# Final normalisation and row replacement at the end of the expert loop: ordering of the scatters into the output

A Trainium2 kernel in Tile, reviewed for correctness before it was run.

## The reference

~~~python
import jax
import jax.numpy as jnp
from jax import lax
import numpy as np
D_MODEL = 1024
BATCH = 1
SEQ = 2048
DEPTH = 1
GRID_W = 64
CTX_LEN = 256
EPS = 1e-6
HGRN_HEADS = 4
HGRN_DK = 128
HGRN_DV = 128
HGRN_W = HGRN_HEADS * HGRN_DK
HGRN_VW = HGRN_HEADS * HGRN_DV
HGRN_CHUNK = 64
SGU_HEADS = 4
SGU_HEAD_DIM = 128
SGU_W = SGU_HEADS * SGU_HEAD_DIM
SGU_CHUNK = 128
ROWS_PER_CHUNK = SGU_CHUNK // GRID_W
MIX_W = HGRN_VW + SGU_W
IN_W = 3 * HGRN_W + 2 * HGRN_VW + 2 * SGU_W
SPLIT_POINTS = (HGRN_W, 2 * HGRN_W, 3 * HGRN_W, 3 * HGRN_W + HGRN_VW,
                3 * HGRN_W + 2 * HGRN_VW, 3 * HGRN_W + 2 * HGRN_VW + SGU_W)
N_GROUPS = 4
EXPERTS_PER_GROUP = 8
N_EXPERTS = N_GROUPS * EXPERTS_PER_GROUP
TOP_K = 2
D_EXPERT = 512
MOE_BLOCK = 128
kernel_name = 'hybrid_hgrn2_sgu_hmoe_dit'
def rmsnorm(x, gain):
    xf = x.astype(jnp.float32)
    y = xf * lax.rsqrt(jnp.mean(xf * xf, axis=-1, keepdims=True) + EPS)
    return (y * gain.astype(jnp.float32)).astype(x.dtype)
def modulate(h, shift, scale):
    return h * (1 + scale) + shift
def flip(t):
    return jnp.flip(t, axis=1)
def _heads(t, n_heads):
    return t.astype(jnp.float32).reshape(t.shape[0], t.shape[1], n_heads, -1)
def forget_gate(z, lb):
    zf = z.astype(jnp.float32)
    lb = lb.astype(jnp.float32)
    log_f = jnp.logaddexp(jnp.log(lb), jnp.log1p(-lb) + jax.nn.log_sigmoid(zf))
    k = (1.0 - lb) * jax.nn.sigmoid(-zf)
    return log_f, k
def split_mixer_inputs(p, lb):
    q, z_fwd, z_bwd, i, g, u, v = jnp.split(p, SPLIT_POINTS, axis=-1)
    lf_fwd, k_fwd = forget_gate(z_fwd, lb[0])
    lf_bwd, k_bwd = forget_gate(z_bwd, lb[1])
    h = HGRN_HEADS
    return (_heads(q, h), _heads(i, h), _heads(lf_fwd, h), _heads(k_fwd, h),
            _heads(lf_bwd, h), _heads(k_bwd, h), g, u, v)
def hgrn_chunk(q, k, v, log_f, s0):
    b, l = q.shape[0], q.shape[1]
    n = l // HGRN_CHUNK
    def blocks(t):
        return t.reshape(b, n, HGRN_CHUNK, t.shape[2], t.shape[3])
    q, k, v, log_f = blocks(q), blocks(k), blocks(v), blocks(log_f)
    cum = jnp.cumsum(log_f, axis=2)
    ref = cum[:, :, HGRN_CHUNK // 2 - 1][:, :, None]
    tot = cum[:, :, -1]
    scores = jnp.einsum('bnihd,bnjhd->bnhij', q * jnp.exp(cum - ref), k * jnp.exp(ref - cum))
    lower_tri = jnp.tril(jnp.ones((HGRN_CHUNK, HGRN_CHUNK), dtype=bool))
    scores = jnp.where(lower_tri, scores, 0.0)
    o_intra = jnp.einsum('bnhij,bnjhe->bnihe', scores, v)
    u = jnp.einsum('bnjhd,bnjhe->nbhde', k * jnp.exp(tot[:, :, None] - cum), v)
    decay = jnp.exp(tot).transpose(1, 0, 2, 3)
    def step(s, inp):
        d, un = inp
        return d[..., None] * s + un, s
    s_final, s_start = lax.scan(step, s0, (decay, u))
    o_inter = jnp.einsum('bnihd,nbhde->bnihe', q * jnp.exp(cum), s_start)
    return (o_intra + o_inter).reshape(b, l, q.shape[3], v.shape[4]), s_final
def hgrn_final_state(k, v, log_f):
    cum = jnp.cumsum(log_f, axis=1)
    return jnp.einsum('blhd,blhe->bhde', k * jnp.exp(cum[:, -1:] - cum), v)
def hgrn_bidirectional(q, i, lf_f, k_f, lf_b, k_b, s0_f, s0_b):
    o_f, s_f = hgrn_chunk(q, k_f, i, lf_f, s0_f)
    o_b, s_b = hgrn_chunk(flip(q), flip(k_b), flip(i), flip(lf_b), s0_b)
    return o_f + flip(o_b), s_f, s_b
def head_rmsnorm(o, gain):
    o = o * lax.rsqrt(jnp.mean(o * o, axis=-1, keepdims=True) + EPS)
    return o.reshape(o.shape[0], o.shape[1], -1) * gain.astype(jnp.float32)
def spatial_gating(u, v, gain, w_s, b_s, n_chunks):
    b = u.shape[0]
    v = rmsnorm(v, gain).reshape(b, n_chunks, SGU_CHUNK, SGU_HEADS, SGU_HEAD_DIM)
    mixed = jnp.einsum('hij,bnjhd->bnihd', w_s, v) + b_s.T[None, None, :, :, None]
    return u * mixed.reshape(u.shape)
def mixer_output(o, g, u, v, n_chunks, hgrn_gain, sgu_gain, w_s, b_s, w_o):
    hg = (head_rmsnorm(o, hgrn_gain) * jax.nn.silu(g.astype(jnp.float32))).astype(g.dtype)
    sg = spatial_gating(jax.nn.gelu(u), jax.nn.gelu(v), sgu_gain, w_s, b_s, n_chunks)
    return jnp.concatenate([hg, sg], axis=-1) @ w_o
def hier_moe(h, w_group, b_group, w_router, b_router, w_gate, w_up, w_down):
    t, d = h.shape
    logits_g = (h @ w_group).astype(jnp.float32) + b_group.astype(jnp.float32)
    p_group = jax.nn.softmax(logits_g, axis=-1)
    g_sel = jnp.argmax(logits_g, axis=-1)
    p_sel = jnp.take_along_axis(p_group, g_sel[:, None], axis=-1)
    logits_e = ((h @ w_router).astype(jnp.float32) + b_router.astype(jnp.float32))
    logits_e = logits_e.reshape(t, N_GROUPS, EXPERTS_PER_GROUP)
    logits_in = jnp.take_along_axis(logits_e, g_sel[:, None, None], axis=1)[:, 0]
    top_logits, top_idx = lax.top_k(logits_in, TOP_K)
    combine = p_sel * jax.nn.softmax(top_logits, axis=-1)
    expert = (g_sel[:, None] * EXPERTS_PER_GROUP + top_idx).reshape(-1)
    n_slots = t * TOP_K
    order = jnp.argsort(expert)
    e_sorted = expert[order]
    tok_sorted = order // TOP_K
    counts = jax.ops.segment_sum(jnp.ones((n_slots,), jnp.int32), expert, num_segments=N_EXPERTS)
    padded = (counts + MOE_BLOCK - 1) // MOE_BLOCK * MOE_BLOCK
    pad_end = jnp.cumsum(padded)
    pad_start = pad_end - padded
    start = jnp.cumsum(counts) - counts
    dest = pad_start[e_sorted] + jnp.arange(n_slots) - start[e_sorted]
    n_blocks = -(-n_slots // MOE_BLOCK) + N_EXPERTS
    buf = jnp.zeros((n_blocks * MOE_BLOCK, d), h.dtype).at[dest].set(h[tok_sorted])
    block_expert = jnp.minimum(
        jnp.searchsorted(pad_end, jnp.arange(n_blocks) * MOE_BLOCK, side='right'), N_EXPERTS - 1)
    def expert_block(args):
        xb, e = args
        return (jax.nn.silu(xb @ w_gate[e]) * (xb @ w_up[e])) @ w_down[e]
    out = lax.map(expert_block, (buf.reshape(n_blocks, MOE_BLOCK, d), block_expert))
    y_sorted = out.reshape(-1, d)[dest] * combine.reshape(-1)[order][:, None].astype(h.dtype)
    return jax.ops.segment_sum(y_sorted, tok_sorted, num_segments=t)
def setup_inputs(seed: int = 0) -> dict:
    key = jax.random.key(seed)
    ks = jax.random.split(key, 24)
    d = D_MODEL
    def nrm(k, shape, scale):
        return jax.random.normal(k, shape, jnp.float32) * scale
    return {
        'x': nrm(ks[0], (BATCH, SEQ, d), 1.0),
        'c': nrm(ks[1], (BATCH, d), 1.0),
        'ctx': nrm(ks[2], (BATCH, CTX_LEN, d), 1.0),
        'c_ctx': nrm(ks[3], (d,), 1.0),
        'norm1': 1.0 + nrm(ks[4], (DEPTH, d), 0.02),
        'norm2': 1.0 + nrm(ks[5], (DEPTH, d), 0.02),
        'w_mod': nrm(ks[6], (DEPTH, d, 6 * d), 0.5 * d ** -0.5),
        'b_mod': nrm(ks[7], (DEPTH, 6 * d), 0.02),
        'w_in': nrm(ks[8], (DEPTH, d, IN_W), d ** -0.5),
        'lb_logits': nrm(ks[9], (DEPTH, 2, HGRN_W), 0.5),
        'hgrn_norm': 1.0 + nrm(ks[10], (DEPTH, HGRN_VW), 0.02),
        'sgu_norm': 1.0 + nrm(ks[11], (DEPTH, SGU_W), 0.02),
        'sgu_w': nrm(ks[12], (DEPTH, SGU_HEADS, SGU_CHUNK, SGU_CHUNK), SGU_CHUNK ** -0.5),
        'sgu_b': 1.0 + nrm(ks[13], (DEPTH, SGU_HEADS, SGU_CHUNK), 0.02),
        'w_out': nrm(ks[14], (DEPTH, MIX_W, d), MIX_W ** -0.5),
        'w_group': nrm(ks[15], (DEPTH, d, N_GROUPS), d ** -0.5),
        'b_group': nrm(ks[16], (DEPTH, N_GROUPS), 0.01),
        'w_router': nrm(ks[17], (DEPTH, d, N_EXPERTS), d ** -0.5),
        'b_router': nrm(ks[18], (DEPTH, N_EXPERTS), 0.01),
        'w_gate': nrm(ks[19], (DEPTH, N_EXPERTS, d, D_EXPERT), d ** -0.5),
        'w_up': nrm(ks[20], (DEPTH, N_EXPERTS, d, D_EXPERT), d ** -0.5),
        'w_down': nrm(ks[21], (DEPTH, N_EXPERTS, D_EXPERT, d), D_EXPERT ** -0.5),
        'final_norm': 1.0 + nrm(ks[22], (d,), 0.02),
    }
def reference(x, c, ctx, c_ctx, norm1, norm2, w_mod, b_mod, w_in, lb_logits, hgrn_norm,
              sgu_norm, sgu_w, sgu_b, w_out, w_group, b_group, w_router, b_router,
              w_gate, w_up, w_down, final_norm):
    b, l, d = x.shape
    rows = l // GRID_W
    n_lat_chunks = rows // ROWS_PER_CHUNK
    n_ctx_chunks = ctx.shape[1] // SGU_CHUNK
    lb_cum = jnp.cumsum(jax.nn.softmax(lb_logits.astype(jnp.float32), axis=0), axis=0)
    lower_bound = jnp.maximum(lb_cum - lb_cum[0:1], 0.0)
    s_zero = jnp.zeros((b, HGRN_HEADS, HGRN_DK, HGRN_DV), jnp.float32)
    y = ctx
    for layer in range(DEPTH):
        last = layer == DEPTH - 1
        mod_lat = jax.nn.silu(c) @ w_mod[layer] + b_mod[layer]
        mod_ctx = jax.nn.silu(c_ctx) @ w_mod[layer] + b_mod[layer]
        sh1, sc1, g1, sh2, sc2, g2 = jnp.split(mod_lat[:, None, :], 6, axis=-1)
        csh1, csc1, cg1, csh2, csc2, cg2 = jnp.split(mod_ctx[None, None, :], 6, axis=-1)
        p_lat = modulate(rmsnorm(x, norm1[layer]), sh1, sc1) @ w_in[layer]
        p_ctx = modulate(rmsnorm(y, norm1[layer]), csh1, csc1) @ w_in[layer]
        q, i, lf_f, k_f, lf_b, k_b, g, u, v = split_mixer_inputs(p_lat, lower_bound[layer])
        cq, ci, clf_f, ck_f, clf_b, ck_b, cg, cu, cv = split_mixer_inputs(p_ctx, lower_bound[layer])
        if last:
            s_f = hgrn_final_state(ck_f, ci, clf_f)
            s_b = hgrn_final_state(flip(ck_b), flip(ci), flip(clf_b))
        else:
            co, s_f, s_b = hgrn_bidirectional(cq, ci, clf_f, ck_f, clf_b, ck_b, s_zero, s_zero)
            out_ctx = mixer_output(co, cg, cu, cv, n_ctx_chunks, hgrn_norm[layer], sgu_norm[layer],
                                   sgu_w[layer], sgu_b[layer], w_out[layer])
            y = y + cg1 * out_ctx
        lo, _, _ = hgrn_bidirectional(q, i, lf_f, k_f, lf_b, k_b, s_f, s_b)
        out_lat = mixer_output(lo, g, u, v, n_lat_chunks, hgrn_norm[layer], sgu_norm[layer],
                               sgu_w[layer], sgu_b[layer], w_out[layer])
        x = x + g1 * out_lat
        moe_w = (w_group[layer], b_group[layer], w_router[layer], b_router[layer],
                 w_gate[layer], w_up[layer], w_down[layer])
        h2_lat = modulate(rmsnorm(x, norm2[layer]), sh2, sc2).reshape(-1, d)
        if last:
            f_lat = hier_moe(h2_lat, *moe_w).reshape(b, l, d)
        else:
            h2_ctx = modulate(rmsnorm(y, norm2[layer]), csh2, csc2).reshape(-1, d)
            f_all = hier_moe(jnp.concatenate([h2_lat, h2_ctx], axis=0), *moe_w)
            f_lat = f_all[: b * l].reshape(b, l, d)
            y = y + cg2 * f_all[b * l:].reshape(y.shape)
        x = x + g2 * f_lat
    return rmsnorm(x, final_norm)
_first_inputs = setup_inputs
def setup_inputs(seed=0):
    import zlib
    import numpy as np
    out = dict(_first_inputs(seed))
    spreads = {}
    factors = {}
    for name, (base, spread) in spreads.items():
        noise = np.random.default_rng([zlib.crc32(name.encode()), seed]).standard_normal(out[name].shape)
        drawn = base * np.exp(spread * noise) if base else spread * noise
        out[name] = jnp.asarray(drawn.astype(out[name].dtype))
    for name, factor in factors.items():
        out[name] = (out[name] * factor).astype(out[name].dtype)
    return out
_narrow_inputs = setup_inputs
def setup_inputs(seed=0):
    out = dict(_narrow_inputs(seed))
    wider = {'ctx': 12.0,
     'c_ctx': 12.0,
     'norm1': 5.77,
     'norm2': 5.01,
     'hgrn_norm': 12.0,
     'sgu_norm': 11.19,
     'sgu_b': 11.7,
     'b_group': 12.0,
     'b_router': 11.02,
     'final_norm': 3.18}
    for name, times in wider.items():
        mean = out[name].mean()
        out[name] = (mean + times * (out[name] - mean)).astype(out[name].dtype)
    return out
_drawn_inputs = setup_inputs
def setup_inputs(seed=0):
    import zlib
    import numpy as np
    out = dict(_drawn_inputs(seed))
    spreads = {}
    factors = {'ctx': 8.0, 'c_ctx': 8.0, 'b_group': 3.314}
    for name, (base, spread) in spreads.items():
        noise = np.random.default_rng([zlib.crc32(name.encode()), seed]).standard_normal(out[name].shape)
        drawn = base * np.exp(spread * noise) if base else spread * noise
        out[name] = jnp.asarray(drawn.astype(out[name].dtype))
    for name, factor in factors.items():
        out[name] = (out[name] * factor).astype(out[name].dtype)
    return out
~~~

## The kernel before

This version failed with a data race:

~~~text
RaceCondition: Single-core race (core 0)
WRITE(out) without proper synchronization with prior op WRITE(out) that updates DMASW3_49 to 288, but this WRITE only waited on DMASW3_49 >= 208. Both are SDMA packets (numbered per (queue, engine) ring, over the whole run, in the order their producers registered them): prior is packet #107 on SWDGE queue 0 (qPoolDynamic) engine 11; current is packet #108 on SWDGE queue 0 (qPoolDynamic) engine 1: different SDMA engines of one queue, and nothing but a waited semaphore orders packets across engines. Remedy: wait the earlier DMA's semaphore before issuing the later one, or keep every packet of on [cut]
Prior Instruction I-23394 :  PL DMACopy wait:S[DVE_49]>=2274 out=[dt.float32@out_set:[[1024, 2048], [1, 1024]]] in=[dt.float32@xg0_9919_set:[[1024, 128], [1, 1024]], dt.int32@index_7867_set+46:[[64, 128], [1, 1]], R[Pool_val_2047_23392]] queue=qPoolDynamic mode=Copy oob_is_err=False cce_op=AluOpType.bypass single_packet=False ant_dge_precooked=False  update:S[DMASW3_49]+=16
Current Instruction I-23398 :  PL DMACopy wait:S[DVE_49]>=2275 out=[dt.float32@out_set:[[1024, 2048], [1, 1024]]] in=[dt.float32@xg1_9920_set:[[1024, 128], [1, 1024]], dt.int32@index_7867_set+47:[[64, 128], [1, 1]], R[Pool_val_2047_23396]] queue=qPoolDynamic mode=Copy oob_is_err=False cce_op=AluOpType.bypass single_packet=False ant_dge_precooked=False  update:S[DMASW4_49]+=16
~~~

Parts that the change does not touch are left out, as marked.

~~~python
from contextlib import ExitStack, nullcontext
import concourse.bass as bass
import concourse.tile as tile
from concourse import mybir
from concourse.masks import make_identity
F32 = mybir.dt.float32
F32R = mybir.dt.float32r
BF16 = mybir.dt.bfloat16
I32 = mybir.dt.int32
U8 = mybir.dt.uint8
AF = mybir.ActivationFunctionType
ALU = mybir.AluOpType
AX = mybir.AxisListType
PSUM = bass.MemoryType.PSUM
DRAM = bass.MemoryType.DRAM
P = 128
D = 1024
KD = D // P
T = 2048
NT = T // P
NB = T // 512
TC = 256
W = 512
H = 4
C = 64
NG = 4
NE = 32
EPS = 1e-6
MINB, MAXB, STEP = T * 2 // P, T * 2 // P + NE - 1, 4
NJ = MAXB + 3
EXP_AND_LN = 6
LAG = 2
CQ, CZF, CZB, CI, CG, CU, CV = (512 * n for n in range(7))
class Mixer:
# ... lines 35 to 50 left out
    def rstd(self, out, ss, n, pool):
        nc = self.nc
        ms = pool.tile(list(out.shape), F32, tag="ms", name="ms", bufs=2)
        nc.vector.tensor_scalar(ms, ss, 1.0 / n, EPS, op0=ALU.mult, op1=ALU.add)
        nc.gpsimd.tensor_tensor(out, ms, self.nhalf[: out.shape[0]].to_broadcast(list(out.shape)), op=ALU.pow)
    def constants(self):
        nc, I = self.nc, self.I
        cp = self.cp = self.ctx.enter_context(self.tc.tile_pool(name="cp", bufs=1))
        self.ident = cp.tile([P, P], F32, name="ident")
        make_identity(nc, self.ident)
        self.nhalf = cp.tile([P, 1], F32, name="nhalf")
        nc.gpsimd.memset(self.nhalf, -0.5)
        self.epsc = cp.tile([P, 1], F32, name="epsc")
        nc.gpsimd.memset(self.epsc, EPS)
        self.ones = cp.tile([P, P], F32, name="ones")
        nc.gpsimd.memset(self.ones, 1.0)
        self.onesr = cp.tile([P, P], F32R, name="onesr")
        nc.vector.tensor_copy(self.onesr, self.ones)
        self.colT = cp.tile([P, 44], F32, name="colT")
        self.silT = cp.tile([P, KD, 2], F32, name="silT")
        self.A1 = cp.tile([P, KD, 2], F32, name="A1")
        self.B1 = cp.tile([P, KD, 2], F32, name="B1")
    def columns(self, mp):
        nc, I = self.nc, self.I
        rows = mp.tile([44, P], F32, name="rows")
        nc.sync.dma_start(rows[0:8], I["c"].rearrange("o (k p) -> (o k) p", p=P))
        nc.sync.dma_start(rows[8:16], I["c_ctx"].rearrange("(k p) -> k p", p=P))
        nc.sync.dma_start(rows[16:24], I["norm1"].rearrange("o (k p) -> (o k) p", p=P))
        nc.sync.dma_start(rows[24:28], I["hgrn_norm"].rearrange("o (k p) -> (o k) p", p=P))
        nc.sync.dma_start(rows[28:44], I["b_mod"][:, : 2 * D].rearrange("o (k p) -> (o k) p", p=P))
        ps = self.psum("t1")
        nc.tensor.transpose(ps[:, :44], rows, self.ident[:44, :44])
        nc.vector.tensor_copy(self.colT, ps[:, :44])
        nc.scalar.activation(self.silT.rearrange("p k j -> p j k"), ps[:, :16].rearrange("p (j k) -> p j k", j=2), AF.Silu)
    def modulation(self, mp, norm):
        nc, I = self.nc, self.I
        acc = [self.psum("mm") for _ in range(3)]
        last = mp.tile([P, 2, 512], F32, name="last")
        x, up = [], []
        pt = self.psum("t1")
        for k in range(KD):
            if k in (2, 4):
                x.append(norm(len(x)))
            if k in (4, 6):
                up.append(self.h_up(*x[len(up)], (("t0", "t0"), ("t1", "t2"))[len(up)]))
            w = mp.tile([P, 4, 512], F32, name="wmod", bufs=6)
            src = I["w_mod"][0, k * P : (k + 1) * P, : 2 * D].rearrange("p (n m) -> p n m", n=4)
# ... lines 98 to 118 left out
        row = mp.tile([2, 1536], F32, name="modrow")
# ... lines 120 to 126 left out
        m = mp.tile([P, 2 * KD, 2], F32, name="modT")
# ... lines 128 to 132 left out
    def psum(self, tag):
        t = self.pp.tile([P, 512], F32, tag=tag, name="ps_" + tag, bufs=self.pbufs[tag])
        return t
    def h_norm(self, pool, src):
        nc = self.nc
        x = pool.tile([P, D], F32, tag="x", name="x", bufs=3)
        nc.sync.dma_start(x, src)
        h = pool.tile([P, KD, P], F32, tag="h", name="h", bufs=3)
        st = pool.tile([P, 2], F32, tag="xst", name="xst", bufs=3)
# ... lines 142 to 163 left out
    def w_nat(self, pool, c0, pieces=4):
        nc = self.nc
        hi, lo = [], []
        def more():
            g = len(hi)
            st = pool.tile([P, 2, W], F32, tag="wst", name="wst", bufs=2)
            nc.sync.dma_start(st, self.I["w_in"][0, g * 256 : (g + 1) * 256, c0 : c0 + W].rearrange("(k p) n -> p k n", p=P))
            hi.append(pool.tile([P, 2, W], F32R, tag=f"wnh{g}", name="wnh", bufs=1))
            lo.append(pool.tile([P, 2, W], F32R, tag=f"wnl{g}", name="wnl", bufs=1))
# ... lines 173 to 176 left out
    def context(self, xp, cp, np_, prepare):
        nc, I, tc = self.nc, self.I, self.tc
        cth = cp.tile([P, KD, TC], F32R, name="cth")
        ctl = cp.tile([P, KD, TC], F32R, name="ctl")
        tri = cp.tile([P, 2, P], F32, name="tri")
# ... lines 182 to 186 left out
        with tc.tile_pool(name="mod", bufs=1, reuse_waits="tile") as mp:
# ... lines 188 to 200 left out
        def gates(di, wh, wl):
            for t in range(2):
                ps = project(t, wh, wl)
                z = zs[di, t] = cp.tile([P, W], F32, name=f"z{di}{t}")
                nc.vector.tensor_copy(z, ps)
                e = cp.tile([P, W], F32, tag="e", name="e", bufs=1)
# ... lines 207 to 210 left out
                lf = lfs[di, t] = cp.tile([P, W], F32, name=f"lf{di}{t}")
# ... lines 212 to 239 left out
        for t in range(2):
            ps = project(t, wh, wl)
            ic.append(cp.tile([P, W], F32, name=f"ic{t}"))
            nc.scalar.activation(ic[t], ps, AF.Copy)
        return wh, wl, (lambda: keys(1), lambda: state(0), lambda: state(1))
    def context_and_natural(self, hp):
        nc, I, tc = self.nc, self.I, self.tc
        self.hTh, self.hTl = [], []
        def latents(n):
            pool = hp.enter_context(tc.tile_pool(name=f"hp{n}", bufs=1, side="right", reuse_waits="tile"))
            self.hp.append(pool)
            for b in range(2 * n, 2 * n + 2):
                self.hTh.append(pool.tile([P, KD, 512], F32R, tag=f"hTh{b}", name=f"hTh{b}", bufs=1))
                self.hTl.append(pool.tile([P, KD, 512], F32R, tag=f"hTl{b}", name=f"hTl{b}", bufs=1))
        self.hp = []
        with tc.tile_pool(name="nat", bufs=1, reuse_waits="tile") as np_:
            with tc.tile_pool(name="xp", bufs=1, reuse_waits="tile") as xp:
# ... lines 257 to 261 left out
                with ExitStack() as cs:
                    cp = cs.enter_context(tc.tile_pool(name="ctxp", bufs=1, reuse_waits="tile"))
                    wh, wl, rest = self.context(xp, cp, np_, prepare)
                    for t in range(NT):
# ... lines 266 to 268 left out
                        i = xp.tile([P, W], F32, tag="i", name="i", bufs=2)
# ... lines 270 to 280 left out
            with tc.tile_pool(name="vp", bufs=1, reuse_waits="tile") as vp:
                gn = vp.tile([P, W], F32, name="gn")
                nc.sync.dma_start(gn, I["sgu_norm"].to_broadcast([P, W]))
                sb = vp.tile([P, W], F32, name="sb")
                nc.sync.dma_start(sb, I["sgu_b"].rearrange("o h i -> o (h i)").to_broadcast([P, W]))
                ws = vp.tile([P, H, P], F32, name="ws")
                nc.sync.dma_start(ws, I["sgu_w"][0].rearrange("h i j -> i h j"))
                wsT = vp.tile([P, H, P], F32, name="wsT")
# ... lines 289 to 293 left out
                def values(t):
                    ps = self.natural(t, wh, wl)
                    v = vp.tile([P, W], F32, tag="v", name="v", bufs=3)
                    nc.scalar.activation(v, ps, AF.Gelu_apprx_tanh)
                    sq = vp.tile([P, W], F32, tag="sq", name="sq", bufs=1)
                    st = vp.tile([P, 2], F32, tag="vst", name="vst", bufs=2)
# ... lines 300 to 303 left out
                def mixing(t, v):
# ... lines 305 to 308 left out
                    m = vp.tile([P, W], F32, tag="m", name="m", bufs=2)
# ... lines 310 to 313 left out
                for t in range(NT):
                    v = values(t)
                    if t % 2:
                        self.split_w_out(vp, t // 2)
# ... lines 318 to 321 left out
                self.q(0, wq, vp.tile([P, W], F32, tag="v", name="qo", bufs=3))
# ... lines 323 to 328 left out
    def w_col(self, c0, pool=None, tags=None):
        nc = self.nc
        if pool:
            st, hi, lo = (pool.tile([P, KD, P], t, tag=n, name="wq", bufs=1) for n, t in zip(tags, (F32, F32R, F32R)))
# ... lines 333 to 335 left out
        st = self.wp.tile([P, KD, P], F32, tag="cst", name="cst", bufs=1)
        nc.sync.dma_start(st, self.I["w_in"][0, :, c0 : c0 + P].rearrange("(k p) n -> p k n", p=P))
        hi = self.wp.tile([P, KD, P], F32R, tag="chi", name="chi", bufs=2)
        lo = self.wp.tile([P, KD, P], F32R, tag="clo", name="clo", bufs=2)
# ... lines 340 to 346 left out
    def q_phase(self):
        nc = self.nc
        with self.tc.tile_pool(name="qp", bufs=2, reuse_waits="tile") as qp:
# ... lines 350 to 356 left out
    def q(self, n, wq=None, q=None):
# ... lines 358 to 361 left out
        if q is None:
            q = self.wp.tile([P, 512], F32, tag="gate", name="qo", bufs=2)
        self.nc.scalar.activation(q, ps, AF.Copy)
        self.nc.sync.dma_start(self.q_d[h][b], q)
    def hgrn(self):
# ... lines 367 to 369 left out
        with tc.tile_pool(name="zc", bufs=1, reuse_waits="tile") as zc, ExitStack() as after:
            rmask = zc.tile([P, 8, C + 1], F32, name="rmask")
            nc.vector.memset(rmask, 1.0)
            nc.vector.memset(rmask[:, :, 0:1], 0.0)
            zp = after.enter_context(tc.tile_pool(name="zp", bufs=2, reuse_waits="tile"))
            lf = zc.tile([P, 8, C + 1], F32, name="lf")
            sc = [zc.tile([P, 4, P], F32, name=f"sc{n}") for n in range(2)]
            for n in range(2):
                nc.gpsimd.memset(sc[n], 0.0)
            blocks = []
            for h in range(H):
                for di in range(2):
                    for b in range(NB) if di == 0 else reversed(range(NB)):
                        blocks.append(Block(self, zp, len(blocks), h, di, b, rmask, self.tris[di], lf, sc[len(blocks) % 2]))
            state = None
            for n in range(len(blocks) + 2):
                if n < len(blocks):
                    with tc.issue_after(self.exp_and_ln()) if n == 0 else nullcontext():
                        blocks[n].keys_and_queries()
                if 0 < n <= len(blocks):
                    x = blocks[n - 1]
                    if x.first:
                        state = zp.tile([P, P], F32, name="s0", bufs=2)
                        nc.sync.dma_start(state, self.s0_d[:, x.di, x.h * P : (x.h + 1) * P])
                    state = x.scores_and_states(state)
                if n == len(blocks):
                    self.y[7] = self.mixed(7)
                if n > 1:
                    blocks[n - 2].outputs()
                if n > len(blocks):
                    with tc.issue_after(self.exp_and_ln()):
                        for x in blocks[-2:]:
                            x.norm()
                    self.tail = [i for i in nc.cur_bb.bb.instructions if i.engine == mybir.EngineType.Activation][-1]
                if n < LAG:
                    self.q(H * NB - LAG + n)
                else:
                    self.gate(n - LAG)
                m = n - LAG - len(blocks) + NB
                if m in (0, 2):
                    self.w_out(m // 2)
                if m < 2 and n > 1:
                    blocks[n - 2].norm()
    def exp_and_ln(self):
        nc = self.nc
        ACT = mybir.EngineType.Activation
# ... lines 416 to 419 left out
    def masks(self, pool, masks):
        nc = self.nc
        def new(shape, name, dt=F32):
            return pool.tile(shape, dt, name=name)
# ... lines 424 to 452 left out
    def gate(self, n):
# ... lines 454 to 460 left out
        a = self.wp.tile([P, 512], F32, tag="gate", name="gate", bufs=2)
        nc.scalar.activation(a, ps, AF.Copy)
        nc.sync.dma_start(self.g_d[b][(1, 0)[part]][h], a)
    def split_w_out(self, pool, k):
        st, hi, lo = (pool.tile([P, D], t, name="wo" + n, bufs=1) for n, t in (("s", F32), ("h", F32R), ("l", F32R)))
# ... lines 466 to 469 left out
    def w_out(self, m):
        b = NB - 1 - m
        hi, lo = (self.hp[1].tile([P, 4, D], F32R, tag=f"hT{x}{b}", name=f"wo{x}{m}", bufs=1) for x in "hl")
# ... lines 473 to 475 left out
    def mixed(self, m):
        nc = self.nc
        b, s = m // 2, slice(m % 2 * 256, (m % 2 + 1) * 256)
        yz = self.hp[0].tile([P, 2, KD, 256], F32, tag=f"hTh{m % 2}", name="yz", bufs=1)
# ... lines 480 to 487 left out
        yp = self.hp[0].tile([P, 2, KD, 256], F32R, tag=f"hTl{m % 2}", name="yp", bufs=1)
        self.split(yp[:, 0], yp[:, 1], y)
        return yp[:, 0], yp[:, 1]
    def late_modulation(self, lm):
        nc, I = self.nc, self.I
        for n, name in ((2, "g1"), (3, "b2"), (4, "a2"), (5, "g2")):
            acc = lm.tile([P, D], F32, name="acc", bufs=1)
            for k in range(KD):
                w = lm.tile([P, D], F32, name="wm")
# ... lines 497 to 503 left out
            out = lm.tile([1, D], F32, name="row", bufs=1)
# ... lines 505 to 510 left out
            if name == "a2":
                w = lm.tile([1, D], F32, name="n2", bufs=1)
# ... lines 513 to 515 left out
    def row(self, pool, name):
        r = pool.tile([P, D], F32, name="row_" + name, bufs=1)
        self.nc.sync.dma_start(r, self.rows_d[name].to_broadcast([P, D]))
        return r
    def router(self, lg):
        nc, I = self.nc, self.I
        wr = lg.tile([P, KD, NG + NE], F32, name="wr")
        nc.sync.dma_start(wr[:, :, :NG], I["w_group"][0].rearrange("(k p) n -> p k n", p=P))
        nc.sync.dma_start(wr[:, :, NG:], I["w_router"][0].rearrange("(k p) n -> p k n", p=P))
        lb = lg.tile([P, NG + NE], F32, name="lb")
        nc.sync.dma_start(lb[:, :NG], I["b_group"].to_broadcast([P, NG]))
        nc.sync.dma_start(lb[:, NG:], I["b_router"].to_broadcast([P, NE]))
        rows = lg.tile([2 * KD, P], F32, name="ab")
        for n, name in enumerate(("a2", "b2")):
            nc.sync.dma_start(rows[n * KD : (n + 1) * KD], self.rows_d[name].rearrange("o (k p) -> (o k) p", p=P))
        yield wr, lb
        ps = self.psum("t2")
        nc.tensor.transpose(ps[:, : 2 * KD], rows, self.ident[: 2 * KD, : 2 * KD])
        ab = lg.tile([P, 2 * KD], F32, name="abT")
        nc.vector.tensor_copy(ab, ps[:, : 2 * KD])
        ps, shift = self.psum("t2"), lg.tile([1, NG + NE], F32, name="shift")
# ... lines 537 to 543 left out
    def output_projection(self, op, lg):
# ... lines 545 to 548 left out
        with self.tc.tile_pool(name="os", bufs=2, reuse_waits="tile") as os_:
            rows = {"g1": self.row(os_, "g1")}
            loads, evac = [], []
            def project(t, y, between):
                x = os_.tile([P, D], F32, name="x")
                loads.append(nc.sync.dma_start(x, I["x"][0, t * P : (t + 1) * P]).ins)
                yh, yl = (v[:, :, t % 2 * P : (t % 2 + 1) * P] for v in y)
                h = os_.tile([P, D], F32, name="h", bufs=2)
                if len(rows) == 1:
                    rows.update((n, self.row(os_, n)) for n in ("a2", "b2"))
                st = os_.tile([P, 3], F32, name="ost")
                fs = [slice(f * 512, (f + 1) * 512) for f in range(2)]
                for f, s in enumerate(fs):
                    ps = self.psum("mm")
                    for k in range(KD):
# ... lines 564 to 567 left out
                        nc.tensor.matmul(ps, yl[:, k], wh[k][:, s], start=False, stop=k == KD - 1)
                    evac.append(nc.vector.tensor_mul(h[:, s], ps, rows["g1"][:, s]).ins)
                    nc.vector.tensor_add(x[:, s], x[:, s], h[:, s])
                    nc.scalar.activation(h[:, s], x[:, s], AF.Square, accum_out=st[:, f : f + 1])
# ... lines 572 to 574 left out
                def normed(parts=(0, 1)):
                    for s in [fs[f] for f in parts]:
                        nc.vector.scalar_tensor_tensor(h[:, s], x[:, s], st[:, 2:3], rows["a2"][:, s], op0=ALU.mult, op1=ALU.mult)
                        nc.vector.tensor_add(h[:, s], h[:, s], rows["b2"][:, s])
                    if 1 in parts:
                        (nc.sync if t else nc.gpsimd).dma_start(self.h_d[t * P : (t + 1) * P], h)
# ... lines 581 to 597 left out
            for m in reversed(range(NT // 2)):
# ... lines 599 to 601 left out
                for t in (2 * m + 1, 2 * m):
                    xT = os_.tile([P, KD, P], F32, name="xT")
# ... lines 604 to 631 left out
    def routing_start(self, rt):
        nc = self.nc
        def new(shape, name, dt=F32, **iota):
            x = rt.tile([P] + list(shape), dt, name=name)
# ... lines 636 to 638 left out
        R = self.R = {
            "new": new,
            "iota": new([NE], "iota", pattern=[[1, NE]], base=0, channel_multiplier=0),
            "blocks": new([64], "iob", pattern=[[1, 64]], base=0, channel_multiplier=0),
            "rows": new([P], "ior", pattern=[[1, P]], base=0, channel_multiplier=0),
            "tok": new([NT], "tok", pattern=[[P, NT]], base=1, channel_multiplier=1),
            "row": new([1], "row", pattern=[[0, 1]], base=0, channel_multiplier=1),
# ... lines 646 to 655 left out
        R["turn"] = rt.tile([1, NJ], F32, name="turn")
# ... lines 657 to 662 left out
    def choose(self, L, t0, tn, tp):
        nc, R = self.nc, self.R
        ts = slice(t0, t0 + tn)
        def new(shape, name, dt=F32):
            return tp.tile([P] + list(shape), dt, name=name, bufs=1)
# ... lines 668 to 708 left out
        nc.vector.scalar_tensor_tensor(rw, R["blk"][:, :, ts], -float(P), place, op0=ALU.mult, op1=ALU.add)
        nc.vector.tensor_tensor(R["at"][:, :, ts], R["rows"].unsqueeze(1).unsqueeze(1).to_broadcast([P, 2, tn, P]), rw.unsqueeze(3).to_broadcast([P, 2, tn, P]), op=ALU.is_equal)
        e = new([tn, NG], "e")
        nc.vector.tensor_tensor(e, lg, bc(gm, [tn, NG], 2), op=ALU.subtract)
# ... lines 713 to 721 left out
    def routing(self, rt, rv):
# ... lines 723 to 750 left out
        ex = rt.tile([1, NJ], I32, name="ex")
        exg = rt.tile([1, NJ], I32, name="exg")
# ... lines 753 to 758 left out
        for t in reversed(range(0, NT, 4)):
            ts = slice(t, t + 4)
            b, l = blk[:, :, ts], late[:, :, ts]
            tmp = rv.tile([P, 2, 4, NE], F32, name="starts", bufs=2)
# ... lines 763 to 767 left out
            v = rv.tile([P, 2, 2, 4, 64], F32, tag="xT", name="v", bufs=2)
            wide = lambda x: x.unsqueeze(3).to_broadcast([P, 2, 4, 64])
            nc.vector.tensor_tensor(v[:, 1], R["blocks"].unsqueeze(1).unsqueeze(1).to_broadcast([P, 2, 4, 64]), wide(b), op=ALU.is_equal)
            nc.vector.tensor_tensor(v[:, 0], v[:, 1], wide(R["tok"][:, ts].unsqueeze(1).to_broadcast([P, 2, 4])), op=ALU.mult)
            nc.vector.tensor_tensor(v[:, 1], v[:, 1], wide(R["w"][:, :, ts]), op=ALU.mult)
# ... lines 773 to 783 left out
    def experts(self, mp, sp, pp):
        nc, tc, I = self.nc, self.tc, self.I
        S = self.tab
        xg = [mp.tile([P, D], F32, name=f"xg{n}") for n in range(2)]
        for x in xg:
            nc.gpsimd.memset(x, 0.0)
        acts = [mp.tile([P, 512], F32, name=f"a{n}") for n in range(2)]
        rows = [[sp.tile([P, KD, P], F32R, name=f"x{x}{n}") for x in "hl"] for n in range(2)]
        parts = [[[sp.tile([P, 2, D], F32R, name=f"w{x}{s}{n}") for n in range(2)] for s in range(2)] for x in "hl"]
        g2 = self.row(sp, "g2")
        stage = [[[sp.tile([P, 2, D], F32, name=f"st{s}{part}{n}") for n in range(2)] for part in range(3)] for s in range(2)]
        SP = mybir.EngineType.SP
        pin = tc.keep_in_program_order
        self.last = None
        def load(j, part):
            here = any(i is self.last for i in nc.cur_bb.bb.instructions)
            with tc.issue_after(self.last) if here else nullcontext():
# ... lines 801 to 803 left out
                for n, st in enumerate(stage[j % 2][part]):
                    if part < 2:
                        st = st.rearrange("p k (m n) -> p (k m) n", m=2)
                    dma = nc.sync.dma_start(st, src[:, n], **cond)
                    if (j, part, n) == (1, 1, 1):
                        tc.add_manual_dep(dma.ins, self.got.name, mybir.DependencyInfo(mybir.DependencyClass.Sync, mybir.DependencyReason.DATA), reason="rows first")
            self.last = dma.ins
        place = {}
        def weights(j, part):
# ... lines 813 to 827 left out
        def split(hi, lo, src):
            pin(nc.scalar.activation(hi, src, AF.Copy))
            pin(nc.vector.tensor_tensor(lo, src, hi.bitcast(F32), op=ALU.subtract))
        def fetch(j):
            if j <= MAXB:
                rows = bass.IndirectOffsetOnAxis(ap=S["index"][:, j : j + 1], axis=0)
                dma = nc.gpsimd.indirect_dma_start(xg[j % 2], None, self.h_d[:, :], rows, bounds_check=T - 1, oob_is_err=False)
                self.got = dma.ins
        def turn(x, tag, hi, lo):
            n = x.shape[1] // P
            ps = pp.tile([P, n, P], F32, name=tag, bufs=1)
            for k in range(n):
                pin(nc.tensor.transpose(ps[:, k], x[:, k * P : (k + 1) * P], self.ident))
            split(hi, lo, ps)
        def turn_rows(j):
            turn(xg[j % 2], "turn_x", *rows[j % 2])
        def turn_act(a):
            act = [mp.tile([P, 4, P], F32R, tag="a" + x, name="a" + x, bufs=2) for x in "hl"]
            turn(a, "turn_a", *act)
            return act
        def bank():
            return pp.tile([P, 512], F32, name="bank", bufs=3)
        def product(j, part, ks, ps):
            (hi, lo), (xh, xl) = weights(j, part), rows[j % 2]
            for k in ks:
                for n, (m, w) in enumerate(((xh, hi), (xh, lo), (xl, hi))):
                    pin(nc.tensor.matmul(ps, m[:, k], w(k), start=k == n == 0, stop=k == KD - 1 and n == 2))
        def down(j, act, ks, ps):
            hi, lo = weights(j, 2)
            for k in ks:
                for f in range(2):
                    for n, (m, w) in enumerate(((act[0], hi), (act[0], lo), (act[1], hi))):
                        pin(nc.tensor.matmul(ps[:, f], m[:, k], w(k, f), start=k == n == 0, stop=k == 3 and n == 2))
        def collect(j, ps, y=None):
            y = mp.tile([P, D], F32, tag="y", name="y", bufs=1) if y is None else y
            pin(nc.vector.scalar_tensor_tensor(y, ps.rearrange("p f n -> p (f n)"), S["weight"][:, j : j + 1], g2, op0=ALU.mult, op1=ALU.mult))
            rows = bass.IndirectOffsetOnAxis(ap=S["index"][:, j : j + 1], axis=0)
            nc.gpsimd.indirect_dma_start(self.acc_d[:, :], rows, y, None, bounds_check=T - 1, oob_is_err=False, compute_op=ALU.add)
        def sums():
            return pp.tile([P, 2, 512], F32, name="sums", bufs=1)
        def steps(js, end=None):
            for j in js:
                a = acts[j % 2]
                if end is None:
                    fetch(j + 2)
                pg = bank()
                product(j, 0, range(4), pg)
                if j:
                    high(j - 1, 2, 0)
                    high(j - 1, 2, 1)
                    low(j - 1, 2, 0, end)
                    act = turn_act(acts[(j - 1) % 2])
                    low(j - 1, 2, 1, end)
                if end is not None:
                    yield
                product(j, 0, range(4, KD), pg)
                if j:
                    high(j, 1, 0)
                    low(j, 1, 0, end)
                    pin(nc.scalar.activation(a, pg, AF.Silu))
                high(j, 1, 1)
                low(j, 1, 1, end)
                if not j:
                    pin(nc.scalar.activation(a, pg, AF.Silu))
                if j:
                    pd = sums()
                    down(j - 1, act, range(2), pd)
                    if j != end:
                        turn_rows(j + 1)
                    down(j - 1, act, range(2, 4), pd)
                    collect(j - 1, pd)
                else:
                    turn_rows(j + 1)
                pu = bank()
                product(j, 1, range(KD), pu)
                if j != end:
                    high(j + 1, 0, 0)
                    low(j + 1, 0, 0, end)
                    high(j + 1, 0, 1)
                    pin(nc.vector.tensor_mul(a, a, pu))
                    low(j + 1, 0, 1, end)
                else:
                    for n in range(2):
                        high(j, 2, n)
                        low(j, 2, n, end)
                    pin(nc.vector.tensor_mul(a, a, pu))
                if j + 1 == end:
                    yield
        def run(work):
            for _ in work:
                pass
        def finish(j):
            a, b = j % 2, 1 - j % 2
            at = 1 - place[j, 0]
            for k in ((j - 1, 2), (j, 1), (j + 1, 0), (j, 2), (j + 1, 1), (j + 1, 2)):
                place[k] = at
                at = 1 - at
            work = steps(range(j, j + 2), j + 1)
            free = [t[:, n] for s, part in ((a, 0), (a, 1), (b, 0), (a, 2), (b, 1), (b, 2)) for t in stage[s][part] for n in range(2)]
            scale, xs, (y, _, square, _) = free[0], free[1 : NT + 1], free[-4:]
            nc.sync.dma_start(scale, I["final_norm"].unsqueeze(0).to_broadcast([P, D]))
            load = lambda ts: [nc.sync.dma_start(xs[t], self.acc_d[t * P : (t + 1) * P]) for t in ts]
            stores, replaced, begun = [], [], []
            def norm(x, then):
                rstd = mp.tile([P, 3], F32, tag="rstd", name="rstd", bufs=4)
                pin(nc.scalar.activation(square, x, AF.Square, accum_out=rstd[:, 0:1]))
                pin(nc.vector.tensor_scalar(rstd[:, 1:2], rstd[:, 0:1], 1.0 / D, EPS, op0=ALU.mult, op1=ALU.add))
                nc.gpsimd.tensor_tensor(rstd[:, 2:3], rstd[:, 1:2], self.nhalf, op=ALU.pow)
                begun.append((x, rstd, then))
                if len(begun) > 2:
                    end()
            def end():
                x, rstd, then = begun.pop(0)
                pin(nc.vector.scalar_tensor_tensor(x, x, rstd[:, 2:3], scale, op0=ALU.mult, op1=ALU.mult))
                then(x)
            def store(t):
                return lambda x: stores.append(nc.sync.dma_start(self.out[0, t * P : (t + 1) * P], x).ins)
            def changed(j):
                return bass.IndirectOffsetOnAxis(ap=S["index"][:, j : j + 1], axis=0)
            def replace(j):
                def then(x):
                    dma = nc.gpsimd.indirect_dma_start(self.out[0], changed(j), x, None, bounds_check=T - 1, oob_is_err=False).ins
                    for i in stores:
                        tc.add_manual_dep(dma, i.name, mybir.DependencyInfo(mybir.DependencyClass.Sync, mybir.DependencyReason.DATA), reason="all rows first")
                    for i in replaced:
                        tc.declare_no_dep(dma, i.name, reason="rows of both blocks get the same values")
                    replaced.append(dma)
                return then
            next(work)
            next(work)
            load(range(11))
            next(work)
            load(range(11, 15))
            run(work)
            load(range(15, NT))
            act = turn_act(acts[b])
            pd = sums()
            down(j + 1, act, range(4), pd)
            for t in range(4):
                norm(xs[t], store(t))
            collect(j + 1, pd, y)
            for n in range(2):
                nc.gpsimd.indirect_dma_start(xg[n], None, self.acc_d[:, :], changed(j + n), bounds_check=T - 1, oob_is_err=False)
            for t in range(4, NT):
                norm(xs[t], store(t))
            for n in range(2):
                norm(xg[n], replace(j + n))
            end()
            end()
        for part in range(3):
            load(0, part)
        place[0, 0] = 0
        for n in range(2):
            split(parts[0][0][n], parts[1][0][n], stage[0][0][n])
        fetch(0)
        high(0, 1, 0)
        low(0, 1, 0)
        turn_rows(0)
        for part in range(3):
            load(1, part)
        load(2, 0)
        fetch(1)
        run(steps(range(MINB - 2)))
        with ExitStack() as behind:
            last = {i.engine: i for i in nc.cur_bb.bb.instructions}
            for engine in (SP, mybir.EngineType.PE, mybir.EngineType.Activation, mybir.EngineType.DVE, mybir.EngineType.Pool):
                behind.enter_context(tc.issue_after(last[engine]))
            count = nc.values_load(S["count"][0:1, 0:1], min_val=MINB, max_val=MAXB)
        def rest(j):
            if j + 2 >= MAXB:
                finish(j)
                return
            with tc.If(count > j + 2) as more:
                run(steps(range(j, j + STEP)))
                rest(j + STEP)
            with more.Else():
                finish(j)
        rest(MINB - 2)
class Block:
    def __init__(self, mx, zp, n, h, di, b, rmask, tri, lf, sc):
        self.mx, self.nc, self.zp, self.h, self.di, self.b = mx, mx.nc, zp, h, di, b
        self.rmask, self.tri, self.lf, self.sc = rmask, tri, lf, sc
        self.first = n % NB == 0
        self.clear = n % NB < 2
        self.order = range(8) if di == 0 else range(7, -1, -1)
    def keys_and_queries(self):
        nc, mx, zp, h, b, lf = self.nc, self.mx, self.zp, self.h, self.b, self.lf
        fwd = self.di == 0
        if self.first and (h or self.di):
            mx.wz = mx.w_col((CZF, CZB)[self.di] + h * P)
        q = zp.tile([P, 512], F32, tag="q", name="q", bufs=1)
        nc.sync.dma_start(q, mx.q_d[h][b])
        z = mx.project(mx.wz, b)
        z3 = z.rearrange("p (c t) -> p c t", t=C)
        if fwd:
            inc, exc, tot, turned = slice(1, C + 1), slice(0, C), C, slice(None)
        else:
            inc, exc, tot, turned = slice(0, C), slice(1, C + 1), 0, slice(None, None, -1)
        mid = C // 2
        if self.first:
            nc.vector.memset(lf[:, :, C - tot : C - tot + 1], 0.0)
        a = zp.tile([P, 512], F32, name="a", bufs=1)
        nc.scalar.activation(a, z, AF.Abs)
        nc.scalar.activation(a, a, AF.Exp, scale=-1.0)
        nc.scalar.activation(a, a, AF.Ln, bias=1.0)
        nc.vector.scalar_tensor_tensor(lf[:, :, inc], z3, 0.0, a.rearrange("p (c t) -> p c t", t=C), op0=ALU.min, op1=ALU.subtract)
        cum = zp.tile([P, 8, C + 1], F32, name="cum", bufs=1)
        cumf, maskf, lff = (t.rearrange("p c t -> p (c t)") for t in (cum, self.rmask, lf))
        nc.vector.tensor_tensor_scan(cumf[:, turned], maskf, lff[:, turned], 0.0, op0=ALU.mult, op1=ALU.add)
        r = zp.tile([P, 8, C + 1], F32, name="r", bufs=1)
        nc.vector.tensor_tensor(r, cum, cum[:, :, mid : mid + 1].to_broadcast([P, 8, C + 1]), op=ALU.subtract)
        g = zp.tile([P, 3, 8], F32, name="g", bufs=2)
        nc.vector.tensor_copy(g[:, 0], cum[:, :, mid])
        nc.vector.tensor_copy(g[:, 1], r[:, :, tot])
        nc.vector.tensor_copy(g[:, 2], cum[:, :, tot])
        nc.scalar.activation(g, g, AF.Exp)
        A, B = (0, 1) if fwd else (1, 0)
        pick = lambda x, c: x.rearrange("p (j c) -> p j c", c=2)[:, :, c]
        wide = lambda x, c: pick(x, c).unsqueeze(2).to_broadcast([P, 4, C])
        both = self.both = zp.tile([P, 4], F32, name="both")
        nc.vector.tensor_mul(both, pick(g[:, 2], A), pick(g[:, 2], B))
        qx = self.qx = zp.tile([P, 512], F32, name="qx")
        kx = self.kx = zp.tile([P, 512], F32, name="kx")
        kp = self.kp = zp.tile([P, 512], F32, name="kp", bufs=1)
        qp = self.qp = zp.tile([P, 512], F32, name="qp", bufs=3)
        ka = self.ka = zp.tile([P, 4, C], F32, name="ka", bufs=1)
        qb = self.qb = zp.tile([P, 4, C], F32, name="qb", bufs=1)
        qx3 = qx.rearrange("p (c t) -> p c t", t=C)
        chunk = lambda x, c: x.rearrange("p (j c) t -> p j c t", c=2)[:, :, c]
        fours = lambda x: x.rearrange("p (a m) t -> p a m t", m=2)
        m = zp.tile([P, 8, C], F32, tag="a", name="km", bufs=1)
# ... lines 1059 to 1065 left out
        ke = self.ke = zp.tile([P, 256], F32, name="ke", bufs=1)
# ... lines 1067 to 1081 left out
    def scores_and_states(self, state):
# ... lines 1083 to 1085 left out
        iv = self.iv = zp.tile([P, 4, P], F32, name="iv")
# ... lines 1087 to 1106 left out
        kt = zp.tile([P, 4, P], F32, tag="kt", name="kt", bufs=1)
# ... lines 1108 to 1118 left out
        for j in range(4) if fwd else reversed(range(4)):
            self.states[j] = state
            new = zp.tile([P, P], F32, name="state", bufs=9)
            nc.vector.scalar_tensor_tensor(new, state, self.both[:, j : j + 1], pu[:, j * P : (j + 1) * P], op0=ALU.mult, op1=ALU.add)
            state = new
        return state
    def outputs(self):
        nc, mx, zp, h, b = self.nc, self.mx, self.zp, self.h, self.b
        fwd = self.di == 0
        o = self.o = zp.tile([P, 512], F32, name="o")
# ... lines 1129 to 1140 left out
    def norm(self):
# ... lines 1142 to 1144 left out
        sq = zp.tile([P, 512], F32, tag="a", name="sq", bufs=1)
        nc.scalar.activation(sq, o, AF.Square)
        sh, sl = (zp.tile([P, 512], F32R, tag=t, name="sq" + t, bufs=1) for t in ("q", "kt"))
# ... lines 1148 to 1155 left out
def layer(tc, ctx, I, out=None):
    nc = tc.nc
    dram = ctx.enter_context(tc.tile_pool(name="dram", bufs=1, space=DRAM))
    M = Mixer(tc, ctx, I, dram)
    M.out = out
    M.i_d = [dram.tile([4, P, W], F32, name=f"i_d{b}") for b in range(NB)]
    M.mix_d = [dram.tile([H, P, 512], F32, name=f"mix_d{b}") for b in range(NB)]
    M.q_d, M.o_d = ([[dram.tile([P, 512], F32, name=f"{n}_d{h}{b}") for b in range(NB)] for h in range(H)] for n in "qo")
    M.n_d = [dram.tile([H, P, 512], F32, name=f"n_d{b}") for b in range(NB)]
    M.wo_d = [[dram.tile([4, P, D], F32, name=f"wo{x}_d{m}") for m in range(2)] for x in "hl"]
    M.g_d = [[dram.tile([H, P, 512], F32, name=f"{n}_d{b}") for n in "gu"] for b in range(NB)]
    M.h_d = dram.tile([T, D], F32, name="h_d")
    M.acc_d = dram.tile([T, D], F32, name="acc_d")
    M.rows_d = {n: dram.tile([1, D], F32, name=n + "_d") for n in ("g1", "a2", "b2", "g2")}
    M.constants()
    M.s0_d = dram.tile([P, 2, W], F32, name="s0_d")
    M.pbufs = {"mm": 3, "t0": 2, "t1": 2, "t2": 1}
    left = ExitStack()
    def pool(name, **kw):
        return tc.tile_pool(name=name, reuse_waits="tile", **kw)
    with tc.tile_pool(name="pp", bufs=1, space=PSUM) as pp:
        M.pp = pp
        hp = ExitStack()
        with pool("ms", bufs=1) as ms:
            M.tris = [ms.tile([P, 3 * 4 * C], U8, name=f"masks{di}") for di in range(2)]
# ... lines 1181 to 1186 left out
        M.tab = {
            "index": tab.tile([P, 64], I32, name="index"), "weight": tab.tile([P, 64], F32, name="weight"),
            "expert": tab.tile([1, NJ], I32, name="expert"), "fresh": tab.tile([1, NJ], I32, name="fresh"), "count": tab.tile([1, 1], I32, name="count"),
        }
        with pool("lg", bufs=1, side="right") as lg:
            L = lg.tile([P, NT, NG + NE], F32, name="L")
# ... lines 1193 to 1197 left out
_INS = ['x', 'c', 'ctx', 'c_ctx', 'norm1', 'norm2', 'w_mod', 'b_mod', 'w_in', 'lb_logits', 'hgrn_norm', 'sgu_norm',
        'sgu_w', 'sgu_b', 'w_out', 'w_group', 'b_group', 'w_router', 'b_router', 'w_gate', 'w_up', 'w_down', 'final_norm']
_OUT = (1, T, D)
def kernel(**inputs):
# ... lines 1202 to 1206 left out
    for name in _INS:
        a = np.ascontiguousarray(inputs[name])
        arrays["in_" + name] = a
        aps[name] = nc.dram_tensor("in_" + name, a.shape, mybir.dt.from_np(a.dtype), kind="ExternalInput").ap()
    out = nc.dram_tensor("out", _OUT, F32, kind="ExternalOutput").ap()
# ... lines 1212 to 1216 left out
~~~

## The change

The last two expert blocks overlap with the final RMSNorm. All sixteen row tiles of the accumulator are normed and stored, the rows that blocks j and j+1 changed are gathered again and normed, and these are then scattered over the stored rows. The change drops the declaration that the two scatters are independent, along with the list that fed it. The second scatter is then ordered behind the first by the ordinary dependency on `out`.

~~~diff
--- before.py
+++ after.py
@@ -926,9 +926,9 @@
             free = [t[:, n] for s, part in ((a, 0), (a, 1), (b, 0), (a, 2), (b, 1), (b, 2)) for t in stage[s][part] for n in range(2)]
             scale, xs, (y, _, square, _) = free[0], free[1 : NT + 1], free[-4:]
             nc.sync.dma_start(scale, I["final_norm"].unsqueeze(0).to_broadcast([P, D]))
             load = lambda ts: [nc.sync.dma_start(xs[t], self.acc_d[t * P : (t + 1) * P]) for t in ts]
-            stores, replaced, begun = [], [], []
+            stores, begun = [], []
             def norm(x, then):
                 rstd = mp.tile([P, 3], F32, tag="rstd", name="rstd", bufs=4)
                 pin(nc.scalar.activation(square, x, AF.Square, accum_out=rstd[:, 0:1]))
                 pin(nc.vector.tensor_scalar(rstd[:, 1:2], rstd[:, 0:1], 1.0 / D, EPS, op0=ALU.mult, op1=ALU.add))
@@ -948,11 +948,8 @@
                 def then(x):
                     dma = nc.gpsimd.indirect_dma_start(self.out[0], changed(j), x, None, bounds_check=T - 1, oob_is_err=False).ins
                     for i in stores:
                         tc.add_manual_dep(dma, i.name, mybir.DependencyInfo(mybir.DependencyClass.Sync, mybir.DependencyReason.DATA), reason="all rows first")
-                    for i in replaced:
-                        tc.declare_no_dep(dma, i.name, reason="rows of both blocks get the same values")
-                    replaced.append(dma)
                 return then
             next(work)
             next(work)
             load(range(11))
~~~

## The check

The check is the build for the chip, then a run in the instruction-level simulator with its race detector on. The run must end, and the outputs must be finite and agree with the reference within bounds. The ways it can end:

A. it passes
B. a data race: two accesses to the same memory (SBUF, PSUM or DRAM) that nothing orders, a PSUM bank conflict among them
C. a semaphore race: a wait that different increments can meet, or an increment or clear that is not ordered with a wait and can change what the wait sees
D. deadlock or hang: instructions wait on each other for ever, whether the build finds the cycle, the simulator stops, or the run times out
E. NaN or inf turns up in an output or on the way
F. wrong values: finite, but they differ from the reference by more than the check allows
G. a read of memory that was never written or still holds another tile's data, or an access out of bounds
H. the build refuses the kernel: no space, an operand or instruction that the hardware rules do not allow, or a check of the builder such as low-precision accumulation
I. the chip stops the program with an error

## The review, before the run

**What failed before.** The report names two writes of `out`, both SWDGE on `qPoolDynamic`: the scatter with index column 46 and the one with column 47. These are the two `replace` calls of `finish(46)`. The second waited on DMASW3 only to 208, while the first raises it to 288. Equal values in shared rows do not order packets. The Trainium skill ("DMA: Bandwidth & Descriptors") says nothing orders DMAs across the SDMA engines except a completed semaphore wait. `tc.declare_no_dep(dma, i.name, ...)` covers exactly this pair.

**After the change.** Both scatters name all of `self.out[0]` (`[[1024, 2048], [1, 1024]]`), so write-after-write tracking gives the second a wait on the first. This is the place that deserves the least trust. `out` is a plain `nc.dram_tensor`, not a tile of the DRAM pool, and the stores still carry explicit `add_manual_dep` edges. If plain DRAM tensors were untracked, the deletion would change nothing and the same race would return. Against that, `declare_no_dep` only makes sense where an automatic edge exists to be dropped, and its reason text argues why that edge was unneeded. The manual edges then look redundant.

**Stores before scatters.** With `len(begun) > 2` the queue runs two behind. `norm(xg[0])` ends row tile 14, and `norm(xg[1])` ends tile 15. The two final `end()` calls issue the scatters. All 16 stores are in `stores` by then, so both scatters get all 16 edges. The failed run reported no store against a scatter.

**Deadlock.** The second scatter waits for a DMA issued earlier on Pool. Both `pow` operations for `xg` are issued before either scatter, and nothing the first scatter needs comes after the second. No cycle arises.

**Accumulator.** `acc_d` is a pool tile.
- Rows 0–10 load after `collect(j-1)`.
- Rows 11–14 load before `collect(j)` is traced.
- Row 15 loads after it.
- Early loads may miss the contributions of j and j+1, but exactly those rows are in `changed(j)` and `changed(j + 1)`.
- Both gathers follow `collect(j + 1, pd, y)`, so a token in both blocks gets the same final row twice, and either order of the scatters gives the right result.

**Duplicates in one scatter.** A block belongs to one expert, and a token's two experts are distinct, so indices do not repeat within a DMA. Padding falls past `bounds_check=T - 1`.

**Buffers.**
- `free` has 6 × 2 × 2 = 24 slices: `scale` 0, `xs` 1–16, `y` 20, `square` 22. They do not overlap each other.
- Stage reuse is tracked on the same tiles.
- `rstd` has four buffers for at most three pending norms, and each is released by its `end()`.
- `xg` was zeroed by `memset` and later holds finite rows, so dropped gather rows stay finite.

**Indices.** `rest` reaches `finish(62)` at most. It uses columns 62 and 63 of a 64-column table, which is in bounds.

**Other races.** The failing instruction was the last output write of the taken branch. The simulator had therefore run everything before it without a report, and only that write and the end of the kernel remain.

**Build.** `replaced` has no remaining use, and `stores, begun = [], []` matches. No memory is added.

**Numerics.** The edit does not touch arithmetic. The earlier run stopped before the comparison, so agreement is not shown, but the split-product matmuls keep the low parts and the replacement logic is sound.

Chances: A 73%, B 16%, C 1%, D 2%, E 1%, F 4%, G 1%, H 2%, I 0%.

Forecast: A

## The result

The version passed the check.

## Why

**The pair that raced.** The previous version stopped on two indirect writes of `out` on `qPoolDynamic`, one with index column 46 and one with column 47. Those are the two `replace` scatters of `finish(46)`. The report says that the second "only waited on DMASW3_49 >= 208" while the first "updates DMASW3_49 to 288". The packets were on SDMA engines 11 and 1, so sharing a queue gave no order.

The only code removed is `tc.declare_no_dep(dma, i.name, ...)` and the list `replaced` that fed it. With those gone the check passes. The two runs together show that an automatic dependency exists between two writes of `self.out[0]`, and that the declaration had been dropping it. The resulting wait is not printed.

**Why order costs no correctness.** Both gathers into `xg` follow `collect(j + 1, pd, y)`. A token found in both blocks is therefore read from `acc_d` with all its contributions, normed by the same operations and written twice with the same values. The reason text "rows of both blocks get the same values" was a true statement about values. It did not order the two writes, whose printed patterns both cover all of `out`, and the detector checks order. The row indices themselves are not printed.

**Stores before scatters.** `begun` runs two entries behind. After sixteen row tiles it still holds tiles 14 and 15. `norm(xg[0])` ends tile 14 and `norm(xg[1])` ends tile 15, so all sixteen entries are in `stores` before the two last `end()` calls issue the scatters. The `add_manual_dep` loop then covers each of them. Putting an `xg` entry into `begun` ahead of the last row tiles would leave their stores off that list; whether tracking alone would order them was not run.

**No cycle.** In the order of the code, Pool gets the two `pow` operations for `xg` first, then the first scatter, then the second. The second waits on the first, and the first needs nothing that comes later.

**Stale rows.** Row tiles 0 to 14 are loaded from `acc_d` before `collect(j)` is traced, and tile 15 before `collect(j + 1, pd, y)`. Rows that those two additions change are the rows listed in `changed(j)` and `changed(j + 1)`, so the scatters overwrite every stale one. Replacing only one block could leave old rows in `out`.

**Storage.** `free` has 24 slices. `scale` takes slice 0, `xs` takes 1 to 16, `y` takes 20 and `square` takes 22. `rstd` has four buffers for at most three entries in `begun`.

**What is not settled.** The code unrolls one `finish` per possible end: 30, 34 and so on to 62. The failed run took `finish(46)`, which means a block count from 45 to 48. Whether the passing run took the same branch is not printed, and the other copies are not run for that input. It is also not shown whether the manual edges from `stores` are needed, since the automatic tracking may cover them.

## On a chip

The Trainium skill ("DMA: Bandwidth & Descriptors") says that a DMA's full semaphore count means its data has landed, so a wait on the first scatter should hold on the chip as well, provided that no other DMA in flight on the same semaphore can supply part of the count. No chip run is shown, and neither is the behaviour of the bounds-checked indirect DMAs for padding indices there. Block counts that end in another copy of `finish` are also open, by the code.

## The review in hindsight

The forecast was right. The deciding step was the remark that "`declare_no_dep` only makes sense where an automatic edge exists to be dropped", set against the doubt that `out` is a plain `nc.dram_tensor` and might be untracked. That was an inference from the call's purpose, and the 16% on B was a fair price for it. The pass confirms it.

The step that used the failed run as evidence for everything earlier was also sound in the main. It narrowed the open question to the last write, the end of the kernel and the numerics.

One wording was loose: the "Rows 0–10", "Rows 11–14" and "Row 15" of the review are row tiles of 128 rows each in the code. The conclusion is unaffected. The review also did not say that one run exercises a single copy of `finish`, although it spoke of "the taken branch".

## What to carry to other kernels

When a dependency is waived because two writers store equal values, check whether their bytes can overlap; if they can, the writes still need an order, and two DMAs on one queue do not get it from the queue. Before adding a semaphore or a manual edge, look for a waiver that removes an edge the framework would have made, since deleting it may be the whole repair. After restoring an edge, read the engine's issue order once more to see that the earlier writer needs nothing issued after the later one.
